# A change to a kernel

A Trainium2 kernel in Tile. Each change is traced through the code before it is run; then its result is given, and at the end why.

## The inputs

From the reference program:

~~~python
D_MODEL = 1024
BATCH = 1
SEQ = 1024
DEPTH = 1
CHUNK = 64
W_LRU = D_MODEL
LRU_HEADS = 16
LRU_HEAD_DIM = W_LRU // LRU_HEADS
CONV_WIDTH = 4
LRU_C = 8.0
W_POOL = D_MODEL
POOL_WINDOWS = (2, 4, 8, 16)
POOL_GROUPS = len(POOL_WINDOWS)
POOL_GROUP_DIM = W_POOL // POOL_GROUPS
LN_EPS = 1e-5
DEEPNORM_ALPHA = (2.0 * DEPTH) ** 0.25
DEEPNORM_BETA = (8.0 * DEPTH) ** -0.25
IN_WIDTH = 2 * W_LRU + 2 * W_POOL + 2 * D_MODEL
kernel_name = "hybrid_rglru_multiscale_pool_gated"
_drawn_inputs = setup_inputs
def setup_inputs(seed: int = 0) -> dict:
    key = jax.random.key(seed)
    ks = jax.random.split(key, 20)
    f32 = jnp.float32
    x = jax.random.normal(ks[0], (BATCH, SEQ, D_MODEL), f32)
    w_in = jax.random.normal(ks[1], (DEPTH, D_MODEL, IN_WIDTH), f32) * D_MODEL ** -0.5
    b_in = 0.01 * jax.random.normal(ks[2], (DEPTH, IN_WIDTH), f32)
    conv_w = jax.random.normal(ks[3], (DEPTH, CONV_WIDTH, W_LRU), f32) * CONV_WIDTH ** -0.5
    conv_b = 0.01 * jax.random.normal(ks[4], (DEPTH, W_LRU), f32)
    w_rgate = jax.random.normal(ks[5], (DEPTH, LRU_HEADS, LRU_HEAD_DIM, LRU_HEAD_DIM), f32) * LRU_HEAD_DIM ** -0.5
    b_rgate = 0.01 * jax.random.normal(ks[6], (DEPTH, W_LRU), f32)
    w_igate = jax.random.normal(ks[7], (DEPTH, LRU_HEADS, LRU_HEAD_DIM, LRU_HEAD_DIM), f32) * LRU_HEAD_DIM ** -0.5
    b_igate = 0.01 * jax.random.normal(ks[8], (DEPTH, W_LRU), f32)
    a_c = jax.random.uniform(ks[9], (DEPTH, W_LRU), f32, 0.9, 0.999)
    sig = a_c ** (1.0 / LRU_C)
    lru_lambda = jnp.log(sig) - jnp.log1p(-sig)
    w_pool = jax.random.normal(ks[10], (DEPTH, POOL_GROUPS, POOL_GROUP_DIM, POOL_GROUP_DIM), f32) * POOL_GROUP_DIM ** -0.5
    b_pool = 0.01 * jax.random.normal(ks[11], (DEPTH, W_POOL), f32)
    pool_scale = 1.0 + 0.1 * jax.random.normal(ks[12], (DEPTH, W_POOL), f32)
    w_proj_a = jax.random.normal(ks[13], (DEPTH, W_LRU, D_MODEL), f32) * (W_LRU ** -0.5 * DEEPNORM_BETA)
    w_proj_b = jax.random.normal(ks[14], (DEPTH, W_POOL, D_MODEL), f32) * (W_POOL ** -0.5 * DEEPNORM_BETA)
    w_out = jax.random.normal(ks[15], (DEPTH, D_MODEL, D_MODEL), f32) * (D_MODEL ** -0.5 * DEEPNORM_BETA)
    b_out = 0.01 * jax.random.normal(ks[16], (DEPTH, D_MODEL), f32)
    ln_gain = 1.0 + 0.02 * jax.random.normal(ks[17], (DEPTH, D_MODEL), f32)
    ln_bias = 0.02 * jax.random.normal(ks[18], (DEPTH, D_MODEL), f32)
    return {"x": x, "w_in": w_in, "b_in": b_in, "conv_w": conv_w, "conv_b": conv_b,
            "w_rgate": w_rgate, "b_rgate": b_rgate, "w_igate": w_igate, "b_igate": b_igate,
            "lru_lambda": lru_lambda, "w_pool": w_pool, "b_pool": b_pool, "pool_scale": pool_scale,
            "w_proj_a": w_proj_a, "w_proj_b": w_proj_b, "w_out": w_out, "b_out": b_out,
            "ln_gain": ln_gain, "ln_bias": ln_bias}
def setup_inputs(seed=0):
    import zlib
    import numpy as np
    out = dict(_drawn_inputs(seed))
    spreads = {}
    factors = {'b_in': 8.0,
     'conv_b': 8.0,
     'w_rgate': 2.686,
     'b_rgate': 200.0,
     'b_igate': 200.0,
     'b_pool': 8.0,
     'pool_scale': 6.966,
     'b_out': 6.838,
     'ln_gain': 23.812,
     'ln_bias': 24.028}
    for name, (base, spread) in spreads.items():
        noise = np.random.default_rng([zlib.crc32(name.encode()), seed]).standard_normal(out[name].shape)
        drawn = base * np.exp(spread * noise) if base else spread * noise
        out[name] = __import__('jax').numpy.asarray(drawn.astype(out[name].dtype))
    for name, factor in factors.items():
        out[name] = (out[name] * factor).astype(out[name].dtype)
    return out
~~~

## The kernel

This version passes the check below. Parts that the changes do not touch are left out, as marked.

~~~python
import re
from contextlib import ExitStack, contextmanager
import numpy as np
from numpy.lib.stride_tricks import as_strided
import concourse.bass as bass
import concourse.tile as tile
from concourse import mybir
from concourse._compat import with_exitstack
F32 = mybir.dt.float32
F32R = mybir.dt.float32r
AF = mybir.ActivationFunctionType
ALU = mybir.AluOpType
P = 128
S = 1024
D = 1024
NK = D // P
H = 512
ALPHA = 2.0 ** 0.25
LRU_C = 8.0
EPS = 1e-5
WINDOWS = (2, 4, 8, 16)
PAD = 16
WARM = 8
NW = 10
NR = 4
NWORK = 10
BANDWIDTH = 270e3
LATEST = 40.0
SWITCH = 4.0
HOLD = 0.3
AHEAD_OF = {"k": 6, "e": 2, "gr": 1, "x": 2}
C_BIN = 0
C_CONVB = 48
C_CONVW = 56
C_BR = 88
C_BI = 96
C_LAM = 104
C_BP = 112
C_PS = 120
NPC = 128
class Ref:
    def __init__(self, tile_, v, chain=()):
        self.tile, self.v, self.chain = tile_, v, chain
    @property
    def shape(self):
        return self.v.shape
    def _view(self, v, name, *a, **k):
        return Ref(self.tile, v, self.chain + ((name, a, k),))
    def __getitem__(self, key):
        return self._view(self.v[key], "__getitem__", key)
    def bitcast(self, dt):
        return self._view(self.v, "bitcast", dt)
    def unsqueeze(self, i):
        return self._view(np.expand_dims(self.v, i), "unsqueeze", i)
    def to_broadcast(self, shape):
        return self._view(np.broadcast_to(self.v, shape), "to_broadcast", shape)
    def rearrange(self, pattern, **sizes):
        left, right = ([[n for n in re.findall(r"\w+", t)] for t in re.findall(r"\([^)]*\)|\w+", side)]
                       for side in pattern.split("->"))
        dims = {}
        for names, n, st in zip(left, self.v.shape, self.v.strides):
            known = 1
            for m in names:
                known *= sizes.get(m, 1)
            for m in reversed(names):
                dims[m] = (sizes.get(m, n // known), st)
                st *= dims[m][0]
        shape, strides = [], []
        for names in right:
            for a, b in zip(names, names[1:]):
                assert dims[a][1] == dims[b][0] * dims[b][1], pattern
            n = 1
            for m in names:
                n *= dims[m][0]
            shape.append(n)
            strides.append(dims[names[-1]][1])
        off = self.offset()
        v = as_strided(as_strided(Ref.base, (off + 1,), (1,))[off:], shape, strides)
        return self._view(v, "rearrange", pattern, **sizes)
    base = np.zeros(1, np.int8)
    def offset(self):
        return self.v.__array_interface__["data"][0] - Ref.base.__array_interface__["data"][0]
    def region(self):
        f = self.tile.width
        r0, c0 = divmod(self.offset(), f)
        rn, cn = 0, 0
        for n, st in zip(self.v.shape, self.v.strides):
            if st >= f:
                rn += (n - 1) * (st // f)
            else:
                cn += (n - 1) * st
        return r0, r0 + rn, c0, c0 + cn
    def place(self):
        t = self.tile.placed()
        for name, a, k in self.chain:
            t = getattr(t, name)(*a, **k)
        return t
class Slot:
    def __init__(self, pool, shape, dt, tag, name):
        self.pool, self.args, self.tag, self.name = pool, (list(shape), dt), tag, name
        self.width = shape[-1] if pool.dram else int(np.prod(shape[1:]))
        self.rows = int(np.prod(shape)) // self.width
        self.real, self.users, self.writes, self.reads = None, [], [], []
        self.where, self.left, self.end = None, 0, 0.0
    def placed(self):
        if self.real is None:
            self.real = self.pool.real.tile(*self.args, tag=self.tag or self.name, name=self.name)
        return self.real
class Pool:
    def __init__(self, real, bufs, dram):
        self.real, self.bufs, self.dram = real, bufs, dram
        self.tags = {}
    def tile(self, shape, dt, tag=None, name=None):
        t = Slot(self, shape, dt, tag, name)
        strides = np.cumprod([1] + list(shape[:0:-1]))[::-1]
        return Ref(t, as_strided(Ref.base, shape, strides))
class Task:
    __slots__ = ("i", "eng", "op", "args", "kw", "outs", "ins", "deps", "users", "time", "wait", "table", "due",
                 "start", "end", "left", "ready", "chain", "dma", "new")
class Plan:
    TABLES = {AF.Sigmoid: {"sig"}, AF.Tanh: {"sig", "exp", "silu"}, AF.Exp: {"exp"}, AF.Sqrt: {"sqrt"}, AF.Silu: {"silu"}}
    def __init__(self, tc):
        self.tc, self.tasks, self.chained, self.last = tc, [], [set()], {}
        for name, eng in (("tensor", "PE"), ("vector", "DVE"), ("scalar", "ACT"), ("gpsimd", "POOL"), ("sync", "SP")):
            setattr(self, name, Engine(self, name, eng))
    @contextmanager
    def in_order(self, *engines):
        self.chained.append(set(engines))
        yield
        self.chained.pop()
    def add(self, name, eng, op, args, kw):
        t = Task()
        t.i, t.eng, t.op, t.args, t.kw = len(self.tasks), eng, (name, op), args, kw
        refs = [a for a in list(args) + list(kw.values()) if isinstance(a, Ref)]
        out = args[0]
        t.outs = [out] if isinstance(out, Ref) else []
        t.ins = refs[1:] if t.outs else refs
        t.deps, t.users, t.new = set(), [], []
        add = kw.get("accum_op") is not None or (op == "matmul" and not kw.get("start"))
        for refs, write in ((t.ins, False), (t.outs, True)):
            for r in refs:
                s = r.tile
                if t.i not in s.users[-1:]:
                    s.users.append(t.i)
                a0, a1, b0, b1 = g = r.region()
                for old in ((s.writes, s.reads) if write else (s.writes,)):
                    for (c0, c1, d0, d1), j in old:
                        if j != t.i and c0 <= a1 and a0 <= c1 and d0 <= b1 and b0 <= d1:
                            t.deps.add(j)
                if write:
                    for old in (s.writes, s.reads):
                        old[:] = [x for x in old if not (a0 <= x[0][0] and x[0][1] <= a1 and b0 <= x[0][2] and x[0][3] <= b1)]
                (s.writes if write else s.reads).append((g, t.i))
                if write and s.where is None and len(s.users) == 1:
                    t.new.append(s)
        t.chain = self.last.get(eng) if eng in ("PE", "POOL") or any(eng in c for c in self.chained) else None
        self.last[eng] = t.i
        self.cost(t, add)
        self.tasks.append(t)
    def cost(self, t, add):
        name, op = t.op
        out = t.args[0]
        n = int(np.prod(out.shape[1:])) if op != "dma_start" else 0
        t.table, t.dma = None, 0.0
        if op == "dma_start":
            src = t.args[1]
            size = 4 * int(np.prod(out.shape))
            both = isinstance(out, Ref) and out.tile.pool.dram and not (isinstance(src, Ref) and not src.tile.pool.dram)
            t.dma = size * (2 if both else 1) / BANDWIDTH
            t.time = 1.05 if t.eng == "POOL" else 0.07
            t.wait = t.time + 1.6 + t.dma
        elif t.eng == "PE":
            rows = t.args[1].shape[0]
            t.time = (n / 2400 + 0.0134) * (0.5 if rows < P else 1.0)
            t.wait = t.time + 0.2
        elif t.eng == "ACT":
            func = t.args[2] if op == "activation" else None
            t.table = self.TABLES.get(func)
            t.time = 0.105 + n * 0.00093 if op == "activation" and func is not AF.Identity else 0.12 + n * 0.00083
            t.wait = t.time + 0.14
        elif t.eng == "DVE":
            if op == "tensor_tensor_scan":
                t.time = 0.06 + n * 0.0021
            elif op in ("tensor_scalar", "memset"):
                t.time = 0.07 + n * (0.00076 if out.tile.name.startswith("xc") else 0.00054)
            elif op == "bn_stats":
                t.time = 0.56
            elif op == "scalar_tensor_tensor" and isinstance(t.args[2], Ref) and n == S:
                t.time = 1.30
            else:
                t.time = 0.065 + n * 0.001045
            t.wait = t.time + 0.14
        else:
            t.time = 0.15 + n * 0.002
            t.wait = t.time + 0.1
    def order(self):
        T = self.tasks
        for t in T:
            for j in t.deps:
                T[j].users.append(t.i)
        clock, pos = 1.5, []
        ideal = {}
        for t in T:
            if t.eng == "PE":
                ideal[t.i] = clock
                clock += t.time
            pos.append(clock)
        for t in reversed(T):
            t.due = ideal.get(t.i, pos[t.i] + LATEST)
            for u in t.users:
                t.due = min(t.due, T[u].due - t.wait)
        tags = {}
        for t in T:
            t.left, t.ready, t.start = len(t.deps), 0.0, None
            for s in t.new:
                s.left = len(s.users)
                if s.tag and not s.pool.dram:
                    tags.setdefault(s.tag, ([0.0] * s.pool.bufs, []))[1].append(s)
        free = {e: 0.0 for e in ("PE", "DVE", "ACT", "POOL", "SP")}
        waiting = {e: [] for e in free}
        pe = [t for t in T if t.eng == "PE"]
        state = {"table": None, "bw": 0.0, "pe": 0}
        def slots(t, now, commit=False):
            when = now
            for s in t.new:
                if s.tag and not s.pool.dram:
                    times, queue = tags[s.tag]
                    ahead = queue.index(s)
                    if ahead >= AHEAD_OF.get(s.tag, 1) or len(times) <= ahead:
                        return None
                    when = max(when, sorted(times)[ahead])
                    if commit:
                        queue.remove(s)
                        times.remove(max((x for x in times if x <= now), default=min(times)))
            return when
        def begin(t, now):
            slots(t, now, True)
            if t.table and state["table"] not in t.table:
                now += 1.29
                state["table"] = min(t.table)
            t.start = now
            free[t.eng] = now + t.time
            if t.dma:
                state["bw"] = max(now + t.time + 1.2, state["bw"]) + t.dma
                t.end = state["bw"] + 0.4
            else:
                t.end = now + t.wait
            for u in t.users:
                u = T[u]
                u.left -= 1
                u.ready = max(u.ready, t.end)
                if u.left == 0 and u.eng != "PE":
                    waiting[u.eng].append(u)
            for r in {x.tile: x for x in t.outs + t.ins}:
                r.left -= 1
                r.end = max(r.end, t.end)
                if r.left == 0 and r.tag and not r.pool.dram:
                    tags[r.tag][0].append(r.end)
        for t in T:
            if t.left == 0 and t.eng != "PE":
                waiting[t.eng].append(t)
        now, done = 0.0, 0
        while done < len(T):
            moved = True
            while moved:
                moved = False
                while state["pe"] < len(pe) and pe[state["pe"]].left == 0:
                    t = pe[state["pe"]]
                    when = slots(t, max(free["PE"], t.ready))
                    if when is None:
                        break
                    begin(t, when)
                    state["pe"] += 1
                    done += 1
                    moved = True
                for e in ("ACT", "DVE", "SP", "POOL"):
                    if free[e] > now:
                        continue
                    can, soon = [], []
                    for t in waiting[e]:
                        if t.chain is not None and T[t.chain].start is None:
                            continue
                        when = slots(t, max(now, t.ready))
                        if when is None:
                            continue
                        if when <= now:
                            can.append(t)
                        elif when < now + 3.0:
                            soon.append((when, t))
                    if e == "ACT":
                        key = lambda t: (t.due + (SWITCH if t.table and state["table"] not in t.table else 0.0), t.i)
                    else:
                        key = lambda t: (t.due, t.i)
                    for t in sorted(can, key=key):
                        end = now + t.time + (1.29 if t.table and state["table"] not in t.table else 0.0)
# ... lines 296 to 310 left out
            if done < len(T):
                if not times:
                    raise RuntimeError("stuck at %.1f: %s" % (now, [(t.op, t.args[0].tile.name if isinstance(t.args[0], Ref) else "", t.i) for e in waiting for t in waiting[e]][:20] + [[(k, len(v[0]), [s.name for s in v[1][:3]]) for k, v in tags.items()], T[pe[state["pe"]].i].args[0].tile.name]))
                now = min(times)
        return sorted(T, key=lambda t: (t.start, t.i))
    def emit(self):
        order = self.order()
        nc = self.tc.nc
        with self.tc.manual_schedule():
            for t in order:
                a = [x.place() if isinstance(x, Ref) else x for x in t.args]
                k = {n: x.place() if isinstance(x, Ref) else x for n, x in t.kw.items()}
                getattr(getattr(nc, t.op[0]), t.op[1])(*a, **k)
class Engine:
    def __init__(self, plan, name, eng):
        self.plan, self.name, self.eng = plan, name, eng
    def __getattr__(self, op):
        return lambda *a, **k: self.plan.add(self.name, self.eng, op, a, k)
@with_exitstack
def layer_kernel(ctx: ExitStack, tc: tile.TileContext, xq, x, w_in, par, wg, w_pool, wpa, wpb, w_out, rows, out):
    nc = Plan(tc)
    def pool(name, bufs, space=None):
        kw = {} if space is None else {"space": space}
        return Pool(ctx.enter_context(tc.tile_pool(name=name, bufs=bufs, **kw)), bufs, space is bass.MemoryType.DRAM)
# ... lines 335 to 337 left out
    rpool = pool("rpool", NR)
    kpool = pool("kpool", NWORK)
# ... lines 340 to 342 left out
    dram = pool("dram", 8, bass.MemoryType.DRAM)
    def xt(name, dt=F32R, shape=(P, 2, H)):
        return xpool.tile(list(shape), dt, tag="x", name=name)
    def wt(name, dt=F32R, shape=(P, 2, H)):
        return wpool.tile(list(shape), dt, tag="w", name=name)
    def rt(name, dt=F32, shape=(P, 2, H)):
        return rpool.tile(list(shape), dt, tag="r", name=name)
    def kt(name, dt=F32, w=S):
        return kpool.tile([P, w], dt, tag="k", name=name)
    def et(name):
        return epool.tile([P, H], F32, tag="e", name=name)
    def bank(name):
        return psum.tile([P, H], F32, tag="ps", name=name)
    HALF = [slice(0, H), slice(H, S)]
    V, A = nc.vector, nc.scalar
    par_sb = const.tile([P, NPC], F32, name="par_sb")
    def pcol(base, c):
        return par_sb[:, base + c:base + c + 1]
    def split(raw, hi, lo):
        A.copy(hi, raw)
        V.tensor_tensor(lo, raw, hi.bitcast(F32), ALU.subtract)
    def passes(ps, w, m, first, last):
        (wh, wl), (mh, ml) = w, m
        for i, (a, b) in enumerate(((wh, mh), (wh, ml), (wl, mh))):
            nc.tensor.matmul(ps, a, b, start=first and i == 0, stop=last and i == 2, skip_group_check=True)
    KQ = 4
    class Weights:
        def __init__(self, name, w1, w2):
            self.name, self.out, self.tiles = name, {}, {}
            self.ra, self.rb = rt(f"ra_{name}"), rt(f"rb_{name}")
            nc.sync.dma_start(self.ra, w1)
            nc.sync.dma_start(self.rb, w2)
        def pair(self, tag, js):
            hi, lo = self.tiles[tag] = wt(f"{tag}h_{self.name}"), wt(f"{tag}l_{self.name}")
            for i, j in enumerate(js):
                self.out[j] = (hi[:, i, :], lo[:, i, :])
            return hi, lo
        def split(self, tag, raw, js):
            split(raw, *self.pair(tag, js))
        def sums75(self, t=None):
            self.sb = self.rb if t is None else t
            V.tensor_tensor(self.sb[:, 1, :], self.rb[:, 0, :], self.rb[:, 1, :], ALU.add)
            V.tensor_tensor(self.sb[:, 0, :], self.ra[:, 0, :], self.rb[:, 0, :], ALU.add)
        def sums63(self, t=None):
            self.sa = self.ra if t is None else t
            V.tensor_tensor(self.sa[:, 0, :], self.sb[:, 1, :], self.ra[:, 0, :], ALU.add)
            V.tensor_tensor(self.sa[:, 1, :], self.sa[:, 0, :], self.ra[:, 1, :], ALU.add)
        def split4(self):
            hl = wt(f"wd_{self.name}")
            split(self.rb[:, 1, :], hl[:, 0, :], hl[:, 1, :])
            self.out[4] = (hl[:, 0, :], hl[:, 1, :])
# ... lines 394 to 407 left out
    def product(ps, w, X, j, first, last):
        for q in range(KQ):
            sl = slice(q * P, (q + 1) * P)
            passes(ps, (w[j][0][:, sl], w[j][1][:, sl]), X[j][q], first and q == 0, last and q == KQ - 1)
    class Group:
        def __init__(self, name, w, X, *takes):
            self.name, self.w, self.X, self.takes = name, w, X, takes
        def mul(self, ps, j, first, last):
            product(ps, self.w, self.X, j, first, last)
        def copied(self, n, ps):
            t = et(f"{n}_{self.name}")
            A.copy(t, ps)
            return t
        def take(self, i, *args):
            self.takes[i](*args)
        def m1(self):
            self.a = bank(f"a_{self.name}")
            self.mul(self.a, 1, True, False)
            self.t1 = self.copied("m1", self.a)
        def m2(self):
            e = bank(f"e_{self.name}")
            self.mul(e, 2, True, True)
            self.take(0, e, self.t1)
        def m6(self):
            self.mul(self.a, 6, False, False)
            self.u2 = self.copied("u2", self.a)
        def m7(self):
            self.c = bank(f"c_{self.name}")
            self.mul(self.c, 7, True, False)
            self.t7 = self.copied("m7", self.c)
        def m5(self):
            self.mul(self.a, 5, False, False)
            self.take(3, self.a, self.t7)
        def m4(self):
            self.mul(self.c, 4, False, True)
            self.take(2, self.c, self.u2)
        def m3(self):
            self.mul(self.a, 3, False, True)
            self.take(1, self.a)
        def sums(self, between):
            self.m7()
            between()
            self.a = bank(f"a_{self.name}")
            self.mul(self.a, 6, True, False)
            self.u2 = self.copied("u2", self.a)
            self.m4()
            self.m5()
        def rest1(self):
            b = bank(f"b_{self.name}")
            self.mul(b, 1, True, True)
            self.t1 = self.copied("m1", b)
            self.takes[4](self.t1)
        def rest3(self):
            self.mul(self.a, 3, False, True)
            self.take(1, self.a, self.t1)
    XA, ZA, XB, ZB, GA, GB = (8 * i for i in range(6))
    order = [("G", 0)]
    for c in range(6):
        order += [("A", c), ("G", c + 1)]
    order += [("A", 6), ("G", 7), ("A", 7)] + [("B", c) for c in range(NK)]
    def blocks_of(kind, c):
        if kind == "A":
            return XA + c, ZA + c
        if kind == "B":
            return XB + c, ZB + c
        sec = GA if c < 4 else GB
        return sec + c % 4, sec + c % 4 + 4
    def weights_steps(i):
        kind, c = order[i]
        n1, n2 = blocks_of(kind, c)
        return Weights(f"{kind}{c}", w_in[n1], w_in[n2])
    def load_group(i):
        w = weights_steps(i)
        for js in ("4", "75", "63 apart", "12") if i >= len(order) - 2 else ("12", "4", "75", "63"):
            w.step(js)
        return w.out
    gw = {}
    def load_g(c):
        raw = gpool.tile([P, P], F32, tag="gr", name=f"gr{c}")
        hi = gpool.tile([P, P], F32R, tag="gh", name=f"gh{c}")
        lo = gpool.tile([P, P], F32R, tag="gl", name=f"gl{c}")
        nc.sync.dma_start(raw, wg[c])
        split(raw, hi, lo)
        gw[c] = hi, lo
    HEAD = [slice(0, 64), slice(64, 128)]
    LO, HI = HEAD
    sc_a = const.tile([P, 8], F32, name="sc_a")
    sc_t = const.tile([P, 8], F32, name="sc_t")
    nps = const.tile([P, 8], F32, name="nps")
    def both(t, m1):
        for sl in HALF:
            V.tensor_tensor(t[:, sl], t[:, sl], m1, ALU.add)
    y_d = {n: dram.tile([NK, P, S], F32, tag=f"y{n}", name=f"y{n}") for n in "ab"}
    def negative(c):
        return HALF[1 if c < KQ else 0]
    def store_y(n, c, y):
        nc.gpsimd.dma_start(y_d[n][c], y)
    jobs = []
    pace = const.tile([P, 32], F32, name="pace")
    paced = const.tile([P, 32], F32, name="paced")
    def run_jobs(n, i=None, t=None):
        if jobs and i is not None:
            A.copy(pace[:, i:i + 1], t[:, 0:1])
            nc.gpsimd.tensor_copy(paced[:, i:i + 1], pace[:, i:i + 1])
        for _ in range(min(n, len(jobs))):
            jobs.pop(0)()
    def add_to(t, u):
        nc.gpsimd.dma_start(t, u, accum_op=ALU.add, max_dma_last_dim=2048)
    def summed(name, *terms):
        t = dram.tile([KQ, P, H], F32, tag=name, name=name)
        jobs.append(lambda: nc.gpsimd.dma_start(t, terms[0]))
        for u in terms[1:]:
            jobs.append(lambda: add_to(t, u))
        return t
    def weight_sums(n, w):
        a11, a12, a21, a22 = (w[KQ * i:KQ * i + KQ, :, KQ * k:KQ * k + KQ, :].rearrange("n p k m -> n p (k m)")
                              for i in range(2) for k in range(2))
        p1 = summed(f"p1{n}", a21, a22)
        p3 = summed(f"p3{n}", a11, a21)
        p2 = summed(f"p2{n}", a11, p1)
        src["w", n] = {1: a11, 2: a12, 4: a22, 5: p1, 6: p2, 7: p3, 3: summed(f"p4{n}", a12, p2)}
    def input_sums1(n):
        b11, b12 = (y_d[n][0:KQ, :, sl] for sl in HALF)
        t1 = summed(f"t1{n}", b11, b12)
        src["x", n] = {1: b11, 5: t1, 7: summed(f"t3{n}", b12), 6: summed(f"t2{n}", t1), 4: summed(f"t4{n}", t1)}
    def input_sums2(n):
        b21, b22 = (y_d[n][KQ:, :, sl] for sl in HALF)
        for j, u in ((6, b22), (7, b22), (4, b22), (4, b21)):
            jobs.append(lambda j=j, u=u: add_to(src["x", n][j], u))
        src["x", n].update({2: b21, 3: b22})
    src = {}
# ... lines 539 to 541 left out
        def c11(ps, m1):
            V.scalar_tensor_tensor(xp[:, 3:3 + H], ps, pcol(C_BIN + XA, c), m1, ALU.add, ALU.add)
        def c12(ps, rest=None):
            if rest is None:
                A.activation(xp[:, 3 + H:], ps, AF.Identity, bias=pcol(C_BIN + XA, c))
            else:
                V.scalar_tensor_tensor(xp[:, 3 + H:], ps, pcol(C_BIN + XA, c), rest, ALU.add, ALU.add)
        def c21(ps, u2):
            V.tensor_tensor(zt[:, HALF[0]], ps, u2, ALU.add)
        def c22(ps, m7):
            V.tensor_tensor(zt[:, HALF[1]], ps, m7, ALU.add)
        def c2(m1):
            both(zt, m1)
        return (xp, zt), (c11, c12, c21, c22, c2)
    def a_front(c, xp, zt):
        xc = kt(f"xc{c}")
        V.tensor_scalar(xc, xp[:, 0:S], pcol(C_CONVW, 4 * c), pcol(C_CONVB, c), ALU.mult, ALU.add)
        for j in range(1, 4):
            V.scalar_tensor_tensor(xc, xp[:, j:j + S], pcol(C_CONVW, 4 * c + j), xc, ALU.mult, ALU.add)
        xh, xl = kt(f"xch{c}", F32R), kt(f"xcl{c}", F32R)
        split(xc, xh, xl)
        A.activation(zt, zt, AF.Silu, bias=pcol(C_BIN + ZA, c), scale=-1.0)
        return xc, xh, xl
# ... lines 565 to 578 left out
        A.activation(a, r, AF.Exp, scale=sc_a[:, c:c + 1])
        t = r
        A.activation(t, r, AF.Tanh, scale=sc_t[:, c:c + 1])
# ... lines 582 to 596 left out
    sg_d = {sec: dram.tile([NK, P, S], F32, tag=f"sg{sec}", name=f"sg{sec}") for sec in (GA, GB)}
    def g_outputs(sec, d):
        t = [kt(f"sg{sec}_{d + 4 * i}") for i in range(2)]
        def done(i, h, src, scale):
            A.activation(t[i][:, HALF[h]], src, AF.Sigmoid, bias=pcol(C_BIN + sec, d + 4 * i), scale=scale)
        def c11(ps, m1):
            V.tensor_tensor(t[0][:, HALF[0]], ps, m1, ALU.add)
        def c12(ps, rest=None):
            if rest is not None:
                V.tensor_tensor(rest, ps, rest, ALU.add)
                ps = rest
            done(0, 1, ps, 1.0)
        def c21(ps, u2):
            V.tensor_tensor(t[1][:, HALF[0]], ps, u2, ALU.add)
        def c22(ps, m7):
            V.tensor_tensor(t[1][:, HALF[1]], ps, m7, ALU.add)
        def store(i):
            nc.gpsimd.dma_start(sg_d[sec][d + 4 * i], t[i])
        def finish():
            done(0, 0, t[0][:, HALF[0]], 1.0)
            store(0)
            A.activation(t[1], t[1], AF.Sigmoid, bias=pcol(C_BIN + sec, d + 4), scale=-1.0)
            store(1)
        def plain(i, ps):
            for h in range(2):
                done(i, h, ps[h], 1.0)
            store(i)
        def c2(m1):
            both(t[1], m1)
        finish.plain = plain
        return finish, (c11, c12, c21, c22, c2)
    rcnt = const.tile([P, PAD], F32, name="rcnt")
# ... lines 629 to 635 left out
        def c11(ps, m1):
            V.scalar_tensor_tensor(xp[:, PAD:PAD + H], ps, pcol(C_BIN + XB, c), m1, ALU.add, ALU.add)
        def c12(ps, rest=None):
            if rest is None:
                A.activation(xp[:, PAD + H:], ps, AF.Identity, bias=pcol(C_BIN + XB, c))
            else:
                V.scalar_tensor_tensor(xp[:, PAD + H:], ps, pcol(C_BIN + XB, c), rest, ALU.add, ALU.add)
        def c21(ps, u2):
            V.tensor_tensor(zt[:, HALF[0]], ps, u2, ALU.add)
        def c22(ps, m7):
            V.tensor_tensor(zt[:, HALF[1]], ps, m7, ALU.add)
        def c2(m1):
            both(zt, m1)
# ... lines 649 to 668 left out
        A.activation(zt, zt, AF.Silu, bias=pcol(C_BIN + ZB, c), scale=-1.0)
        szb[c] = zt
    wp = {}
    def load_wp(g):
        raw = epool.tile([P, 2, 2 * P], F32, tag="e", name=f"wpr{g}")
        hl = wt(f"wp{g}")
        nc.sync.dma_start(raw, w_pool[g].rearrange("(k p) d -> p k d", p=P))
        r2 = raw.rearrange("p k d -> p (k d)")
        split(r2, hl[:, 0, :], hl[:, 1, :])
        wp[g] = hl
    def b_pool(g):
        hl = wp[g]
        for m in range(2):
            c = 2 * g + m
            y = szb[c]
            for h in range(2):
                ps = bank(f"ps_pool{c}_{h}")
                for k in range(2):
                    sl = slice(k * 2 * P + m * P, k * 2 * P + (m + 1) * P)
                    mh, ml = mixed[2 * g + k]
                    passes(ps, (hl[:, 0, sl], hl[:, 1, sl]), (mh[:, HALF[h]], ml[:, HALF[h]]), k == 0, k == 1)
                V.scalar_tensor_tensor(y[:, HALF[h]], ps, pcol(C_BP, c), y[:, HALF[h]], ALU.add, ALU.mult)
            for sl in HALF:
                A.mul(y[:, sl], y[:, sl], nps[:, c:c + 1] if sl == negative(c) else pcol(C_PS, c))
            store_y("b", c, y)
        if g == 1:
            input_sums1("b")
# ... lines 696 to 709 left out
    def w0_part(t, n, a, b):
        return t[n].rearrange("p h (k m) -> p h k m", m=P)[:, :, a:b, :]
    def dma_w0(n, a, b):
        nc.sync.dma_start(w0_part(wr, n, a, b), w_in[first[n]].rearrange("p (h k) m -> p h k m", h=2)[:, :, a:b, :])
    def split_w0(n, a, b):
        split(*(w0_part(t, n, a, b) for t in (wr, wh, wl)))
    def dma_x(q, i, sl=slice(0, S)):
        nc.sync.dma_start(xr[q][i][:, sl], xq[q, i][:, sl])
    def quarter(q, kh, h):
        if kh == h:
            return x13[q][0][:, kh, :], x13[q][1][:, kh, :]
        t = x2[q] if kh else xb[q]
        return t[:, 0, :], t[:, 1, :]
    raws = {(0, 0): (0, 0), (1, 1): (0, 1), (0, 1): (1, 0), (1, 0): (1, 1)}
    def split_x(q, kh, h):
        i, p = raws[kh, h]
        split(xr[q][i][:, HALF[p]], *quarter(q, kh, h))
    ps0 = [[bank(f"ps_s{n}_{h}") for h in range(2)] for n in range(2)]
    def mm0(q, kh, h, n):
        sl = slice(q * P, (q + 1) * P)
        passes(ps0[n][h], (wh[n][:, kh, sl], wl[n][:, kh, sl]), quarter(q, kh, h),
               q == 0 and kh == h, q == KQ - 1 and kh != h)
# ... lines 732 to 745 left out
    X = {j: [None] * KQ for j in range(1, 8)}
# ... lines 747 to 755 left out
    def hi(raw, t):
        A.copy(t, raw)
    def lo(raw, t, u):
        V.tensor_tensor(u, raw, t.bitcast(F32), ALU.subtract)
    def sum57(q):
        t13[q] = xt(f"t13_{q}", F32)
        r = xr[q][0].rearrange("p (i s) -> p i s", i=2)
        V.tensor_tensor(t13[q], r, xr[q][1][:, HALF[0]].unsqueeze(1).to_broadcast((P, 2, H)), ALU.subtract)
    def hi57(q):
        hi(t13[q], x57[q][0])
    def lo57(q):
        lo(t13[q], *x57[q])
    def sum6(q):
        t24[q] = wt(f"t24_{q}", F32)
        V.scalar_tensor_tensor(t24[q][:, 0, :], t13[q][:, 0, :], -1.0, xr[q][0][:, HALF[1]], ALU.mult, ALU.subtract)
    def sum4(q):
        V.scalar_tensor_tensor(t24[q][:, 1, :], t24[q][:, 0, :], -1.0, xr[q][1][:, HALF[1]], ALU.mult, ALU.subtract)
    def hi64(q, i):
        hi(t24[q][:, i, :], x64[q][0][:, i, :])
    def lo64(q, i):
        lo(t24[q][:, i, :], *(t[:, i, :] for t in x64[q]))
# ... lines 777 to 789 left out
    def each(f, qs, *a):
        for q in qs:
            f(q, *a)
# ... lines 793 to 849 left out
    sp = const.tile([P, 8], F32, name="sp")
    y = const.tile([P, 8], F32, name="sp_y")
    z = const.tile([P, 8], F32, name="sp_z")
    z2 = const.tile([P, 8], F32, name="sp_z2")
    acc = const.tile([P, 8], F32, name="sp_acc")
    nl = const.tile([P, 8], F32, name="sp_nl")
# ... lines 856 to 872 left out
    prev_m3 = prev_end = None
    due, last, ends, W = {}, [], [], {}
    weight_sums("a", wpa)
    weight_sums("b", wpb)
    for i in range(1, len(order)):
        kind, c = order[i]
        if i + 1 < len(order):
            W[i + 1] = load_group(i + 1)
        if kind == "B" and c % 2 == 1:
            load_wp(c // 2)
        if i == 1:
            tiles = tiles0
        elif kind == "A":
            tiles, takes = a_outputs(c)
        elif kind == "B":
            tiles, takes = b_outputs(c)
        else:
            finish, takes = g_outputs(GA if c < 4 else GB, c % 4)
        if i > 1:
            g = Group(f"{kind}{c}", W.pop(i), X, *takes)
        def between():
            for f in due.pop(i, []):
                f()
            if prev_m3:
                prev_m3()
            if prev_end:
                prev_end()
        if i == 1:
            prev_m3 = None
        elif i >= len(order) - 2:
            g.sums(between)
            prev_m3 = None
            last.append(g)
        else:
            g.m1()
            g.m2()
            g.m7()
            between()
            g.m6()
            g.m4()
            g.m5()
            if kind == "B" and order[i - 1][0] == "A":
                for f in due.pop(i + 1, []):
                    f()
            prev_m3 = g.m3
        if i >= 2:
            run_jobs(1 if kind == "A" else 2, i, g.t7)
        if kind == "A":
            def prev_end(c=c, tiles=tiles, i=i):
                front = a_front(c, *tiles)
                due.setdefault(i + 2, []).append(lambda: a_gates(c, *front, tiles[1]))
        elif kind == "B":
            def prev_end(c=c, tiles=tiles, i=i):
                for _ in b_front(c, *tiles):
                    pass
                if c % 2 == 1:
                    due.setdefault(i + 2, []).append(lambda: b_pool(c // 2))
        else:
            prev_end = finish
        if i >= len(order) - 2:
            ends.append((c, *tiles))
            prev_end = None
    merge = ctx.enter_context(ExitStack())
    merge.enter_context(nc.in_order("DVE", "ACT", "SP"))
    steps = [("a", j) for j in (1, 2, 6, 5, 3, 7, 4)] + [("b", j) for j in (1, 2, 6, 7, 5, 4, 3)]
    KEEP = {"a": {6: 0, 5: 1}, "b": {6: 0, 7: 1}}
    ops, sgs = {}, {}
    def load(i, t):
        if i >= len(steps):
            return
        n, j = steps[i]
        for k in range(2):
            raw = (rt if t == "x" else wt)(f"{t}{n}{j}r{k}", F32)
            nc.sync.dma_start(raw, src[t, n][j][2 * k:2 * k + 2].rearrange("g p c -> p g c"))
            ops.setdefault(i, []).append((raw,))
    def cast(i, k):
        if i >= len(steps):
            return
        raw, = ops[i][k]
        high, low = ops[i][k] = [xt(f"o{p}{i}_{k}") for p in "hl"]
        if k >= 2 and steps[i][1] in (2, 6):
            A.mul(high, raw, -1.0)
            V.scalar_tensor_tensor(low, raw, -1.0, high.bitcast(F32), ALU.mult, ALU.subtract)
        else:
            split(raw, high, low)
    DONE = {("a", 2): (0, 0), ("a", 7): (KQ, 1), ("a", 4): (KQ, 0), ("a", 3): (0, 1),
            ("b", 2): (0, 0), ("b", 5): (KQ, 1), ("b", 4): (KQ, 0), ("b", 3): (0, 1)}
    def load_sg(i):
        if i >= len(steps) or steps[i] not in DONE:
            return
        n, j = steps[i]
        d, h = DONE[n, j]
        sgs[i] = []
        for k in range(2):
            t = xt(f"sgl{n}{j}_{k}", F32)
            nc.sync.dma_start(t, sg_d[GA if n == "a" else GB][d + 2 * k:d + 2 * k + 2, :, HALF[h]].rearrange("g p c -> p g c"))
            sgs[i] += [t[:, 0, :], t[:, 1, :]]
    sums, mh, ml = {}, {}, {}
    HOMES = {2: (kt, kt), 5: (kt, xt), 4: (xt, rt), 3: (xt, xt)}
    def of(t, d, h):
        return t[d // 2, h][:, d % 2, :]
    def split_m(j, d, h):
        if d % 2 == 0:
            for k, t in enumerate((mh, ml)):
                f = HOMES[j][k]
                t[d // 2, h] = f(f"m{k}{d}{h}", F32R) if f is not kt else f(f"m{k}{d}{h}", F32R).rearrange("p (g s) -> p g s", g=2)
        sign = 1.0 if d < KQ else -1.0
        A.mul(of(mh, d, h), of(sums, d, h), sign)
        V.scalar_tensor_tensor(of(ml, d, h), of(sums, d, h), sign, of(mh, d, h).bitcast(F32), ALU.mult, ALU.subtract)
    wo = {}
    raw_wo = {}
    def load_wo(e, p):
        raw_wo[e, p] = kt(f"wor{e}_{p}").rearrange("p (k n) -> p k n", k=2)
        nc.sync.dma_start(raw_wo[e, p], w_out[2 * p * P:2 * (p + 1) * P, e * H:(e + 1) * H].rearrange("(k p) n -> p k n", p=P))
    def cast_wo(e, p):
        h, l = ((wt if e == 0 else xt)(f"wo{t}{e}_{p}") for t in "hl")
        split(raw_wo.pop((e, p)), h, l)
        for k in range(2):
            wo[e, 2 * p + k] = (h[:, k, :], l[:, k, :])
    for i in range(2):
        for t in "xw":
            load(i, t)
    parts6 = [getattr(g, f) for f in ("rest1", "m2", "rest3") for g in last]
    for k, f in enumerate(parts6):
# ... lines 997 to 999 left out
    def fronts():
        for e in ends:
            yield from b_front(*e)
    pieces = fronts()
    CASTS = [("b", 1, 1), ("b", 1, 3), ("b", 6, 1), ("b", 7, 1)]
    now, later = [], []
    for i, (n, j) in enumerate(steps):
        load_sg(i + 1)
        load(i + 2, "x")
        if (n, j) == ("a", 7):
            b_pool(3)
            input_sums2("b")
            run_jobs(3)
        if j == 1:
            a, c, m1, um = [[None] * KQ for _ in range(4)]
        X_, W_ = ([(hi_[:, k, :], lo_[:, k, :]) for hi_, lo_ in ops[i][o:o + 2] for k in range(2)] for o in (0, 2))
        for g in range(KQ):
            if j == 1:
                a[g] = bank(f"pa_{n}{g}")
            elif j == 7:
                c[g] = bank(f"pc_{n}{g}")
            ps = a[g] if j in (1, 6, 5, 3) else c[g] if j != 2 else bank(f"pe_{n}{g}")
            for q in range(KQ):
                sl = slice(q * P, (q + 1) * P)
                passes(ps, (W_[g][0][:, sl], W_[g][1][:, sl]), X_[q],
                       j in (1, 2, 7) and q == 0, j in (2, 4, 3) and q == KQ - 1)
            cast(i + 1, g)
            if now:
                now.pop(0)()
            if i >= 2:
                next(pieces, None)
            if j == 1:
                m1[g] = et(f"m1_{n}{g}")
                A.copy(m1[g], ps)
            elif j in KEEP[n]:
                if j == 6:
                    um[g] = wt(f"um_{n}{g}", F32, (P, S)) if n == "a" else kt(f"um_{n}{g}")
                A.copy(um[g][:, HALF[KEEP[n][j]]], ps)
            if (n, j) in DONE:
# ... lines 1039 to 1049 left out
                else:
                    V.tensor_tensor(u, t, sgs[i][g], ALU.mult)
                    if j == 3:
                        V.tensor_tensor(of(sums, d, h), of(sums, d, h), u, ALU.add)
                        split_m(j, d, h)
                    else:
                        add_to(of(sums, d, h), u)
                        later.append(lambda j=j, d=d, h=h: split_m(j, d, h))
            if (n, j, g) in CASTS:
                cast_wo(0, CASTS.index((n, j, g)))
        load(i + 2, "w")
        if (n, j) in (("a", 4), ("b", 1)):
            for p in range(2):
                load_wo(0, p if n == "a" else p + 2)
        now, later = later, []
        if (n, j) == ("b", 2):
            run_jobs(1)
    merge.close()
    for p in range(KQ):
        load_wo(1, p)
# ... lines 1070 to 1077 left out
    for s in range(NK):
# ... lines 1079 to 1082 left out
        stats.append(const.tile([P, 4 if s == NK - 1 else 2, 6], F32, name=f"stats{s}"))
    eps = const.tile([P, 1], F32, name="eps")
    nc.gpsimd.memset(eps, EPS)
    def o_mm(ps, s, e, ks, sl=slice(0, H)):
        for k in ks:
            wh, wl = (w[:, sl] for w in wo[e, k])
            h, c = divmod(s * P, H)
            a, b = (of(t, k, h)[:, c:c + P] for t in (mh, ml))
            for i, (l, r) in enumerate(((a, wh), (a, wl), (b, wh))):
                nc.tensor.matmul(ps, l, r, start=(k == 0 and i == 0), stop=(k == NK - 1 and i == 2))
    def o_evac(ps, s, lo, hi):
        w = D // stats[s].shape[1]
        nc.vector.tensor_tensor(zt[s][:, lo:hi], ps, zt[s][:, lo:hi], ALU.add)
        for c in range(lo, hi, w):
            nc.vector.bn_stats(stats[s][:, c // w, :], zt[s][:, c:c + w])
    def o_norm(s):
        mv = const.tile([P, 2], F32, name=f"mv{s}")
        sd = const.tile([P, 1], F32, name=f"sd{s}")
        nc.vector.bn_aggr(mv, stats[s])
        nc.scalar.activation(sd, mv[:, 1:2], AF.Sqrt, bias=eps)
        sls = [slice(e * H, (e + 1) * H) for e in range(2)]
        for sl in sls:
            nc.vector.scalar_tensor_tensor(zt[s][:, sl], zt[s][:, sl], mv[:, 0:1], g_row[:, sl], ALU.subtract, ALU.mult)
        nc.vector.reciprocal(sd, sd)
        for sl in sls:
            nc.vector.scalar_tensor_tensor(zt[s][:, sl], zt[s][:, sl], sd, be_row[:, sl], ALU.mult, ALU.add)
            nc.sync.dma_start(out[s * P:(s + 1) * P, sl], zt[s][:, sl])
    for s in range(NK):
        ps = bank(f"ps_o{s}_0")
# ... lines 1112 to 1114 left out
        ps = bank(f"ps_o{s}_1")
# ... lines 1116 to 1120 left out
        ps = bank(f"ps_o{s}_1_{w.start}")[:, 0:H // 2]
# ... lines 1122 to 1125 left out
def kernel(x, w_in, b_in, conv_w, conv_b, w_rgate, b_rgate, w_igate, b_igate, lru_lambda, w_pool, b_pool,
# ... lines 1127 to 1132 left out
    def blocks(w):
        w = np.asarray(w)
        return np.ascontiguousarray(w.reshape(NK, P, -1, P).transpose(2, 1, 0, 3))
    def cols(v):
        return np.asarray(v).reshape(-1, P).T
# ... lines 1138 to 1165 left out
    args = [nc.dram_tensor(f"in_{n}", a.shape, mybir.dt.from_np(a.dtype), kind="ExternalInput").ap()
            for n, a in arrays.items()]
    o = nc.dram_tensor("out_0", (S, D), F32, kind="ExternalOutput")
# ... lines 1169 to 1173 left out
~~~

## The check

Each version is built for the chip and then run in the instruction-level simulator with its race detector on. The run must end, and the outputs must be finite and agree with the reference within bounds. A version can fail by a data race, a semaphore race, a deadlock, NaN or inf, wrong values, a read of memory that it has not written, or a refusal by the build. The simulator fills memory that was never written with NaN and refuses most reads of bytes that still belong to an earlier tile. Tile gives a tile its slot at its first write; tiles of one tag take their slots in the order in which the code first writes them, while other ready work may be reordered; a deadlock over slots is found when the kernel is built. The race detector takes semaphore waits and drains, with what follows from them, as order. Queue order serves between TensorE's matmuls and transposes, except in the row-tile case below; on another engine it does not order a compute instruction's write after an earlier compute instruction's read, whatever the distance. It also counts as data races, when nothing orders them, two engines on one PSUM bank and 32-partition quadrant, reads included; two matmuls from different row tiles of one tiling mode into one bank and quadrant; and two Pool instructions in which different Q7 cores both read or both write the same 16 partitions, the cores being counted from each operand's start partition. A wait on an engine's compute instruction covers its earlier compute instructions. Most reads of SBUF or PSUM bytes last written under another tensor's name are refused, padding included.

## Change 1, to the kernel above

~~~diff
--- before.py
+++ after.py
@@ -24,10 +24,12 @@
 NW = 10
 NR = 4
 NWORK = 10
-BANDWIDTH = 270e3
+BANDWIDTH = {"SP": 230e3, "POOL": 130e3}
 LATEST = 40.0
 SWITCH = 4.0
 HOLD = 0.3
+SHORT = ("ps", "e")
+SHORT_LATEST = 1.0
 AHEAD_OF = {"k": 6, "e": 2, "gr": 1, "x": 2}
 C_BIN = 0
 C_CONVB = 48
@@ -83,13 +85,15 @@
     def region(self):
         f = self.tile.width
         r0, c0 = divmod(self.offset(), f)
-        rn, cn = 0, 0
-        for n, st in zip(self.v.shape, self.v.strides):
+        rn, bits = 0, 1 << c0
+        for n, st in sorted(zip(self.v.shape, self.v.strides), key=lambda x: x[1]):
             if st >= f:
                 rn += (n - 1) * (st // f)
-            else:
-                cn += (n - 1) * st
-        return r0, r0 + rn, c0, c0 + cn
+            elif st and n > 1:
+                one, bits = bits, 0
+                for k in range(n):
+                    bits |= one << k * st
+        return r0, r0 + rn, bits
     def place(self):
         t = self.tile.placed()
         for name, a, k in self.chain:
@@ -101,7 +105,7 @@
         self.width = shape[-1] if pool.dram else int(np.prod(shape[1:]))
         self.rows = int(np.prod(shape)) // self.width
         self.real, self.users, self.writes, self.reads = None, [], [], []
-        self.where, self.left, self.end = None, 0, 0.0
+        self.held, self.left, self.end = False, 0, 0.0
     def placed(self):
         if self.real is None:
             self.real = self.pool.real.tile(*self.args, tag=self.tag or self.name, name=self.name)
@@ -142,16 +146,16 @@
                 s = r.tile
                 if t.i not in s.users[-1:]:
                     s.users.append(t.i)
-                a0, a1, b0, b1 = g = r.region()
+                a0, a1, b = g = r.region()
                 for old in ((s.writes, s.reads) if write else (s.writes,)):
-                    for (c0, c1, d0, d1), j in old:
-                        if j != t.i and c0 <= a1 and a0 <= c1 and d0 <= b1 and b0 <= d1:
+                    for (c0, c1, d), j in old:
+                        if j != t.i and c0 <= a1 and a0 <= c1 and d & b:
                             t.deps.add(j)
                 if write:
                     for old in (s.writes, s.reads):
-                        old[:] = [x for x in old if not (a0 <= x[0][0] and x[0][1] <= a1 and b0 <= x[0][2] and x[0][3] <= b1)]
+                        old[:] = [x for x in old if not (a0 <= x[0][0] and x[0][1] <= a1 and x[0][2] & b == x[0][2])]
                 (s.writes if write else s.reads).append((g, t.i))
-                if write and s.where is None and len(s.users) == 1:
+                if write and s.tag and not s.pool.dram:
                     t.new.append(s)
         t.chain = self.last.get(eng) if eng in ("PE", "POOL") or any(eng in c for c in self.chained) else None
         self.last[eng] = t.i
@@ -163,12 +167,10 @@
         n = int(np.prod(out.shape[1:])) if op != "dma_start" else 0
         t.table, t.dma = None, 0.0
         if op == "dma_start":
-            src = t.args[1]
             size = 4 * int(np.prod(out.shape))
-            both = isinstance(out, Ref) and out.tile.pool.dram and not (isinstance(src, Ref) and not src.tile.pool.dram)
-            t.dma = size * (2 if both else 1) / BANDWIDTH
+            t.dma = size / BANDWIDTH[t.eng]
             t.time = 1.05 if t.eng == "POOL" else 0.07
-            t.wait = t.time + 1.6 + t.dma
+            t.wait = t.time + 1.9 + t.dma
         elif t.eng == "PE":
             rows = t.args[1].shape[0]
             t.time = (n / 2400 + 0.0134) * (0.5 if rows < P else 1.0)
@@ -206,30 +208,32 @@
                 clock += t.time
             pos.append(clock)
         for t in reversed(T):
-            t.due = ideal.get(t.i, pos[t.i] + LATEST)
+            short = t.eng != "PE" and any(r.tile.tag in SHORT for r in t.ins)
+            t.due = ideal.get(t.i, pos[t.i] + (SHORT_LATEST if short else LATEST))
             for u in t.users:
                 t.due = min(t.due, T[u].due - t.wait)
         tags = {}
         for t in T:
             t.left, t.ready, t.start = len(t.deps), 0.0, None
             for s in t.new:
-                s.left = len(s.users)
-                if s.tag and not s.pool.dram:
+                if s.left == 0:
+                    s.left = len(s.users)
                     tags.setdefault(s.tag, ([0.0] * s.pool.bufs, []))[1].append(s)
         free = {e: 0.0 for e in ("PE", "DVE", "ACT", "POOL", "SP")}
         waiting = {e: [] for e in free}
         pe = [t for t in T if t.eng == "PE"]
-        state = {"table": None, "bw": 0.0, "pe": 0}
+        state = {"table": None, "SP": 0.0, "POOL": 0.0, "pe": 0}
         def slots(t, now, commit=False):
             when = now
             for s in t.new:
-                if s.tag and not s.pool.dram:
+                if not s.held:
                     times, queue = tags[s.tag]
                     ahead = queue.index(s)
                     if ahead >= AHEAD_OF.get(s.tag, 1) or len(times) <= ahead:
                         return None
                     when = max(when, sorted(times)[ahead])
                     if commit:
+                        s.held = True
                         queue.remove(s)
                         times.remove(max((x for x in times if x <= now), default=min(times)))
             return when
@@ -241,14 +245,14 @@
             t.start = now
             free[t.eng] = now + t.time
             if t.dma:
-                state["bw"] = max(now + t.time + 1.2, state["bw"]) + t.dma
-                t.end = state["bw"] + 0.4
+                state[t.eng] = max(now + t.time + 1.2, state[t.eng]) + t.dma
+                t.end = state[t.eng] + 0.7
             else:
                 t.end = now + t.wait
             for u in t.users:
                 u = T[u]
                 u.left -= 1
-                u.ready = max(u.ready, t.end)
+                u.ready = max(u.ready, now + t.time if u.eng == t.eng and not t.dma else t.end)
                 if u.left == 0 and u.eng != "PE":
                     waiting[u.eng].append(u)
             for r in {x.tile: x for x in t.outs + t.ins}:
@@ -911,9 +915,6 @@
             g.m6()
             g.m4()
             g.m5()
-            if kind == "B" and order[i - 1][0] == "A":
-                for f in due.pop(i + 1, []):
-                    f()
             prev_m3 = g.m3
         if i >= 2:
             run_jobs(1 if kind == "A" else 2, i, g.t7)
@@ -933,7 +934,6 @@
             ends.append((c, *tiles))
             prev_end = None
     merge = ctx.enter_context(ExitStack())
-    merge.enter_context(nc.in_order("DVE", "ACT", "SP"))
     steps = [("a", j) for j in (1, 2, 6, 5, 3, 7, 4)] + [("b", j) for j in (1, 2, 6, 7, 5, 4, 3)]
     KEEP = {"a": {6: 0, 5: 1}, "b": {6: 0, 7: 1}}
     ops, sgs = {}, {}
@@ -1006,6 +1006,7 @@
     for i, (n, j) in enumerate(steps):
         load_sg(i + 1)
         load(i + 2, "x")
+        load(i + 2, "w")
         if (n, j) == ("a", 7):
             b_pool(3)
             input_sums2("b")
@@ -1057,7 +1058,6 @@
                         later.append(lambda j=j, d=d, h=h: split_m(j, d, h))
             if (n, j, g) in CASTS:
                 cast_wo(0, CASTS.index((n, j, g)))
-        load(i + 2, "w")
         if (n, j) in (("a", 4), ("b", 1)):
             for p in range(2):
                 load_wo(0, p if n == "a" else p + 2)
~~~

### Trace

1. Hunks, in order.
- Constants: `BANDWIDTH` becomes a dict with keys "SP" and "POOL"; `SHORT = ("ps", "e")` and `SHORT_LATEST` are new.
- `Ref.region`: a column bit mask replaces the column interval; feeds `t.deps`.
- `Slot`: `where` removed, `held` added.
- `Plan.add`: overlap and cover tests use the mask; `t.new` lists the slot at every write to a tagged on-chip tile.
- `cost`: DMA time per queue.
- `order`: due time for readers of "ps" and "e" tiles; `tags` registration; `state` keys; `held` in `slots`; `u.ready` for same-engine users.
- Main loop: the early `due.pop(i + 1, [])` is removed; moves `a_gates(7)`.
- Merge phase: `nc.in_order("DVE", "ACT", "SP")` removed.
- `load(i + 2, "w")` moves from the end of the trip to its start; tag "w", `ops`, `src`.

2. What `Plan` decides. `emit` traces the tasks in the order `sorted(T, key=lambda t: (t.start, t.i))` under `manual_schedule`. Tile derives its semaphores from the accesses in that traced order. A missing entry in `t.deps` would therefore not give a race; it could place a read before its write, giving wrong values or an unwritten read. A shortage of slots would stop either the plan (`RuntimeError("stuck at`) or the build. Both need testing.

3. Is the mask exact? Strides are in elements, since `Ref.base` is int8 and `Pool.tile` builds element strides.
- Tile (P, 2, H), width 1024, view `t[:, 1, :]`: c0 = 512, stride 1 with n = 512 sets bits 512..1023; stride 1024 gives rows 0..127. Same as the interval.
- `w0_part(t, n, a, b)`: strides 1 (128), 128 (b−a), 512 (2). For a=0, b=1 the bits are 0..127 and 512..639; the old interval was 0..639. The dropped dependences concern columns nobody shares.
- `to_broadcast((P, 2, H))`: stride 0 is skipped by `elif st and n > 1`.
- `pcol`: n = 1, bits stay `1 << c0`.
- DRAM `y_d[n][0:KQ, :, sl]`: width 1024, strides 131072 and 1024 count rows 0..511; columns 512..1023 for the second half. Rows stay an interval, which is conservative.
Each k shifts the whole previous set, so the mask is the set of columns addressed. The cover test `x[0][2] & b == x[0][2]`: `&` binds tighter than `==` in Python, so it tests for a subset. A pruned entry overlaps the covering write, which took it as a dependence two lines above, so order is kept transitively.

4. Same-engine `u.ready = now + t.time`. Can a user sort before its producer? A user enters `waiting` only when `u.left == 0`, after `begin` of the producer, and `t.time > 0`, so its start is later. DMAs keep `t.end` through `not t.dma`. The same-engine read-after-write still stands in the traced order, where Tile gives it its wait. For PE tasks the `state["pe"]` index keeps code order, so `start` flags and accumulation into the PSUM banks are unchanged.

5. Slot bookkeeping. `s.left == 0` holds at the first writer only; it is then set to `len(s.users)` ≥ 1, so a slot is queued once. With two independent first writes, such as the halves of `hl[:, 0, :]`, or `t[i][:, HALF[h]]`, whichever starts first commits and sets `held`; the other skips `queue.index(s)`, so no lookup of a removed slot occurs. This is tighter than before, when a later-coded write could start without a slot counted. `r.left` counts per tile per task, as `s.users` does. `s.where` was read on the printed lines only at the replaced line; part of `order` is left out. `BANDWIDTH[t.eng]`: every printed `dma_start` is on `nc.sync` or `nc.gpsimd`, both keys present.

6. Removed early pop. `order` has 1 + 12 + 3 + 8 = 24 entries; ("A", 7) is i = 15, ("B", 0) is i = 16. `prev_end` of i = 15 runs in `between()` of i = 16 and files `a_gates(7)` under `due[17]`. It now runs in `between()` at i = 17, like every other A group two trips later. Who reads its result? `input_sums2` for "a" is called from `a_gates` or elsewhere in left-out lines; its four jobs are queued one trip later. `run_jobs(2)` at i = 17..23 offers 14 pops against formerly 16 from i = 16. Demand: `weight_sums` gives 8 + 8 jobs, `input_sums1("a")` 6, drained at 1 or 2 per trip from i = 2 to 15 (about 20 pops), the rest by i = 16. Then 4 jobs for a2, and 6 from `input_sums1("b")` at `b_pool(1)` (c = 3, i = 19, due 21), with pops at 21, 22, 23 = 6. The four a2 jobs go at 17 and 18, before 21. No job slips past its read. The "k" tiles of group A7 live one trip longer in code order; `AHEAD_OF["k"] = 6` with 10 slots lets later tiles pass.

7. Moved `load(i + 2, "w")`. `ops[i+2]` still receives x, x, w, w, so `k >= 2` in `cast` still marks weights. `src["w", n]` are finished by the early jobs; none is touched by `input_sums2("b")`. Slots of tag "w" (NW = 10): in code order the raws of step i+1 (2 tiles, freed by `cast(i + 1, 2)` and `cast(i + 1, 3)`) now overlap the raws of step i+2 (2 tiles). Add `um` for "a" (4 tiles, step 2 to step 6), `wp3` (1, until `b_pool(3)` at i = 5), and the group weights of `last`, read by `parts6` before the loop. At i = 2..5: 2 + 2 + 4 + 1 = 9 ≤ 10. At i = 5, raws for step 7 queue before nothing they need: `b_pool(3)` takes banks only. In "b": `wo` tiles come two per `cast_wo`, at ("b",1,1), ("b",1,3), ("b",6,1), ("b",7,1). At i = 7: raws of step 8 and 9, plus 2 at g = 1 gives 6; at g = 3, step 8 raws are cast. At i = 9 (j = 6): 4 `wo` + raws 10, 11 + 2 = 10 at g = 1. At i = 10 (j = 7): 6 `wo` + raws 11 (2) + raws 12 (2) = 10, then `cast_wo(0, 3)` at g = 1 asks for 2 more. Tag order puts raws 12 first. Raws 11 are freed by `cast(11, 2)` and `cast(11, 3)`, coded after `cast_wo`. With ACT and DVE chained this would be a cycle; the removed `in_order` breaks it, as the `wo` split simply waits. Those casts need "x" slots only. Afterwards 8 `wo` + raws 12 = 10. At i = 11 raws 13 wait for `cast(12, 2)` and `cast(12, 3)`, which do not depend on them; on SP `t.chain` is None, so other loads pass. The count is tight but has no cycle; the size of the "x" pool is left out.

8. Removed `in_order`. It set `t.chain` only and carried no data. The merge reads (`sgs`, `um`, `m1`, `sums`) go through `Ref` regions; `add_to(of(sums, d, h), u)` writes a region whose overlap with the earlier DVE write and the later `split_m` is recorded. PSUM: `A.copy(m1[g], ps)` and the next matmul into `a[g]` overlap fully, a recorded write-after-read; Tile serializes two engines on one bank.

9. Weighing. No fault follows from the printed lines on every schedule. The possible one is a slot stall after reordering, ending in the plan's `RuntimeError` or a build deadlock. The riskiest access is the `cast_wo(0, 3)` write into tag "w" with all 10 slots held; it is closed by `slots` returning None until `cast(i + 1, g)` frees raws, which no chain now blocks. The version is expected to pass.

Verdict before the run: it passes the check (chance of passing: 70 in 100).

### Result

The version passed the check.

## Why change 1 passed

A near version deadlocked:

~~~text
DeadlockException: Deadlock detected!
Tile rb_A3_1059 (needed by I-1060, InstDMACopy from kernel.py::326) is waiting for a slot of tag 'r' of pool 'rpool' (bufs=4); all of that tag's slots are held by ra_A2_681, ra_A3_987, ra_G3_853, rb_G3_875.
Tile sg32_6_995 (needed by I-996, InstTensorTensor from kernel.py::326) is waiting for a slot of tag 'k' of pool 'kpool' (bufs=10); all of that tag's slots are held by a0_839, i0_780, r0_766, sg32_1_583, sg32_2_899, sg32_5_663, xc1_943, xch1_981, z0_537, z1_836.
If the tiles on a line above must be live at the same time, raise bufs= for their tag or give some of them another tag.
[cut]
~~~

From that version to this one:

~~~diff
--- before.py
+++ after.py
@@ -106,5 +106,5 @@
         self.rows = int(np.prod(shape)) // self.width
         self.real, self.users, self.writes, self.reads = None, [], [], []
-        self.where, self.left, self.end = None, 0, 0.0
+        self.held, self.left, self.end = False, 0, 0.0
     def placed(self):
         if self.real is None:
@@ -156,5 +156,5 @@
                         old[:] = [x for x in old if not (a0 <= x[0][0] and x[0][1] <= a1 and x[0][2] & b == x[0][2])]
                 (s.writes if write else s.reads).append((g, t.i))
-                if write and s.where is None and len(s.users) == 1:
+                if write and s.tag and not s.pool.dram:
                     t.new.append(s)
         t.chain = self.last.get(eng) if eng in ("PE", "POOL") or any(eng in c for c in self.chained) else None
@@ -217,6 +217,6 @@
             t.left, t.ready, t.start = len(t.deps), 0.0, None
             for s in t.new:
-                s.left = len(s.users)
-                if s.tag and not s.pool.dram:
+                if s.left == 0:
+                    s.left = len(s.users)
                     tags.setdefault(s.tag, ([0.0] * s.pool.bufs, []))[1].append(s)
         free = {e: 0.0 for e in ("PE", "DVE", "ACT", "POOL", "SP")}
@@ -227,5 +227,5 @@
             when = now
             for s in t.new:
-                if s.tag and not s.pool.dram:
+                if not s.held:
                     times, queue = tags[s.tag]
                     ahead = queue.index(s)
@@ -234,4 +234,5 @@
                     when = max(when, sorted(times)[ahead])
                     if commit:
+                        s.held = True
                         queue.remove(s)
                         times.remove(max((x for x in times if x <= now), default=min(times)))
~~~

The fragile place is the plan's slot count. Tile gives a tile its slot at its first write in the emitted order, so `Plan.order` must count that same write.

The near version registered a slot only under `s.where is None and len(s.users) == 1`, the first write in code order. A tile such as `t[1]` in `g_outputs` has independent writes to its two halves (`c21`, `c22`), so the later-coded one could be emitted first with no slot counted. The message fits this: `sg32_6_995`, needed by an `InstTensorTensor`, waits while all ten "k" slots are held. `sg32_6` is `t[1]`, and its first writers are those adds. `rb_A3_1059` waits for "r" among four holders, likely the other side of the cycle, though the message is cut.

The earlier passing kernel had the same registration line. The intervals of two halves did not overlap there either, so the old due times and engine timing likely kept such writes from running early; this is not run.

In this version, `if write and s.tag and not s.pool.dram` lists every writer. `if not s.held` makes whichever writer starts first wait for a free slot, and `s.held = True` counts it once. The rule comes from the check's statement on slots and from the code. The pass is a simulator result and the chip is not run.

The trace in hindsight. The forecast was right. Step 5 decided it, noting that a later-coded write formerly started without a counted slot; step 9 ranked tag "w" riskier instead.

Step 5 is false in one example: the two writes of `hl` are not independent, since the second write of `split` reads the first; `t[1]` is a true example.

Step 6 is false in one count, given twice: `input_sums1` queues 5 jobs, not 6 (two for `t1`, one each for `t3`, `t2` and `t4`). Its conclusion stands, since the 6 pops at 21, 22 and 23 cover 5 jobs. Its "about 20 pops" is exactly 7×1 + 7×2 = 21, and its 14 pops against 16 hold.

The counts of tag "w" in step 7 hold on the printed lines.

Steps 6 and 7 rested on left-out lines (`a_gates`, pool sizes). The pass settles the slot-stall doubt.

To carry over. When a kernel reorders its own instructions before emitting them to Tile and models pool slots itself, check that the slot is charged to whichever write of a tile is emitted first, not to the first in code order. Tiles written in independent halves are the case to test.
